# A change to a kernel

A Trainium2 kernel in raw Bass. Each change is traced through the code before it is run; then its result is given, and at the end why.

## The inputs

From the reference program:

~~~python
D_MODEL = 1024
BATCH = 1
SEQ = 512
DEPTH = 1
CHUNK = 64
GMLP_BLOCK = 128
GMLP_GROUPS = 8
GMLP_WIDTH = D_MODEL
GMLP_GROUP_WIDTH = GMLP_WIDTH // GMLP_GROUPS
HEAD_DIM = 64
N_HEADS = D_MODEL // HEAD_DIM
N_KV_HEADS = 4
WINDOW = 128
WINDOW_CHUNKS = WINDOW // CHUNK
ATTN_WIDTH = N_HEADS * HEAD_DIM
KV_WIDTH = N_KV_HEADS * HEAD_DIM
IN_SPLITS = (GMLP_WIDTH, GMLP_WIDTH, ATTN_WIDTH, KV_WIDTH, KV_WIDTH, D_MODEL, D_MODEL)
IN_WIDTH = sum(IN_SPLITS)
N_GROUPS = 4
EXPERTS_PER_GROUP = 8
N_EXPERTS = N_GROUPS * EXPERTS_PER_GROUP
TOP_K = 2
D_EXPERT = D_MODEL // 2
EPS = 1e-6
NEG_INF = -1e30
kernel_name = "hybrid_gmlp_swa_hmoe_block"
_drawn_inputs = setup_inputs
def setup_inputs(seed: int = 0) -> dict:
    key = jax.random.key(seed)
    ks = jax.random.split(key, 24)
    f32 = jnp.float32
    L = DEPTH
    def nrm(k, shape, scale):
        return jax.random.normal(k, shape, f32) * scale
    return {
        "x": nrm(ks[0], (BATCH, SEQ, D_MODEL), 1.0),
        "norm_mix_g": 1.0 + nrm(ks[1], (L, D_MODEL), 0.02),
        "w_in": nrm(ks[2], (L, D_MODEL, IN_WIDTH), D_MODEL ** -0.5),
        "gate_bias": nrm(ks[3], (L, 2 * D_MODEL), 0.1),
        "gmlp_ln_g": 1.0 + nrm(ks[4], (L, GMLP_WIDTH), 0.02),
        "gmlp_ln_b": nrm(ks[5], (L, GMLP_WIDTH), 0.02),
        "gmlp_w_s": nrm(ks[6], (L, GMLP_GROUPS, GMLP_BLOCK, GMLP_BLOCK), 0.5 * GMLP_BLOCK ** -0.5),
        "gmlp_b_s": 1.0 + nrm(ks[7], (L, GMLP_GROUPS, GMLP_BLOCK), 0.1),
        "attn_sinks": nrm(ks[8], (L, N_HEADS), 0.5),
        "w_branch_a": nrm(ks[9], (L, GMLP_WIDTH, D_MODEL), GMLP_WIDTH ** -0.5),
        "w_branch_b": nrm(ks[10], (L, ATTN_WIDTH, D_MODEL), ATTN_WIDTH ** -0.5),
        "w_out": nrm(ks[11], (L, D_MODEL, D_MODEL), D_MODEL ** -0.5),
        "norm_ffn_g": 1.0 + nrm(ks[12], (L, D_MODEL), 0.02),
        "w_router_group": nrm(ks[13], (L, D_MODEL, N_GROUPS), D_MODEL ** -0.5),
        "b_router_group": nrm(ks[14], (L, N_GROUPS), 0.01),
        "w_router_expert": nrm(ks[15], (L, D_MODEL, N_EXPERTS), D_MODEL ** -0.5),
        "b_router_expert": nrm(ks[16], (L, N_EXPERTS), 0.01),
        "w_gate": nrm(ks[17], (L, N_EXPERTS, D_MODEL, D_EXPERT), D_MODEL ** -0.5),
        "w_up": nrm(ks[18], (L, N_EXPERTS, D_MODEL, D_EXPERT), D_MODEL ** -0.5),
        "w_down": nrm(ks[19], (L, N_EXPERTS, D_EXPERT, D_MODEL), D_EXPERT ** -0.5),
        "norm_final_g": 1.0 + nrm(ks[20], (D_MODEL,), 0.02),
    }
def setup_inputs(seed=0):
    import zlib
    import numpy as np
    out = dict(_drawn_inputs(seed))
    spreads = {}
    factors = {'gmlp_ln_g': 3.913,
     'gmlp_ln_b': 4.912,
     'attn_sinks': 3.509,
     'b_router_group': 4.166,
     'b_router_expert': 3.314,
     'norm_final_g': 2.95}
    for name, (base, spread) in spreads.items():
        noise = np.random.default_rng([zlib.crc32(name.encode()), seed]).standard_normal(out[name].shape)
        drawn = base * np.exp(spread * noise) if base else spread * noise
        out[name] = __import__('jax').numpy.asarray(drawn.astype(out[name].dtype))
    for name, factor in factors.items():
        out[name] = (out[name] * factor).astype(out[name].dtype)
    return out
~~~

## The kernel

This version passes the check below. Parts that the changes do not touch are left out, as marked.

~~~python
from collections import namedtuple
from contextlib import ExitStack
import numpy as np
import concourse.bass as bass
from concourse import mybir
F32 = mybir.dt.float32
F32R = mybir.dt.float32r
BF16 = mybir.dt.bfloat16
F16 = mybir.dt.float16
I32 = mybir.dt.int32
ALU = mybir.AluOpType
ACT = mybir.ActivationFunctionType
AX = mybir.AxisListType
P = 128
# ... lines 15 to 18 left out
def build_block(nc, x, norm_mix_g, w_in, gate_bias, gmlp_ln_g, gmlp_ln_b, gmlp_w_s, gmlp_b_s,
                attn_sinks, w_branch_a, w_branch_b, w_out, norm_ffn_g, w_router_group,
                b_router_group, w_router_expert, b_router_expert, w_gate, w_up, w_down,
                norm_final_g, out):
    _, SEQ, D = x.shape
    TT = SEQ // P
    KT = D // P
# ... lines 26 to 28 left out
    HD = D // H
# ... lines 30 to 33 left out
    NE = w_router_expert.shape[2]
    EPG = NE // NG
    DE = w_gate.shape[3]
    FT = DE // P
# ... lines 38 to 44 left out
    FIXED = 4
    SORTED = NE - FIXED
    LIGHT = 12
    LIGHT_ROWS = ROWS // 2
    HEAVY = SORTED - LIGHT
# ... lines 50 to 60 left out
    ROW_JUMPS = [(p, PLACE_ROW[p] - PLACE_ROW[p - 1] - (ROWS if p <= HEAVY else LIGHT_ROWS)) for p in range(1, SORTED)]
# ... lines 62 to 64 left out
    def at(name, shape, dt, kb):
        return nc.alloc_sbuf_tensor_at(name, shape, dt, offset=base + int(kb * KB))
# ... lines 67 to 79 left out
    gate_bs = at("gate_bs", [P, GROUPS, P], F32, 92)
    branch_a = at("branch_a", [P, KT, SEQ], F32, 80)
    x_tok = at("x_tok", [P, TT, D], F32, 96)
    xn_tok = at("xn_tok", [P, TT, D], F32, 112)
    spT_hi = at("spT_hi", [P, KT, SEQ], F32R, 96)
    spT_lo = at("spT_lo", [P, KT, SEQ], F32R, 112)
    mgT_hi = at("mgT_hi", [P, KT, SEQ], F32R, 96)
    mgT_lo = at("mgT_lo", [P, KT, SEQ], F32R, 112)
    raw = [at(f"raw{b}", [P, 2048], F32, 128 + 8 * b) for b in range(2)]
    whi = [at(f"whi{b}", [P, 2048], F32R, 144 + 8 * b) for b in range(2)]
    wlo = [at(f"wlo{b}", [P, 2048], F32R, 160 + 8 * b) for b in range(2)]
    kT = at("kT", [P, 2, SEQ], F32, 176)
    probs = [at(f"probs{b}", [P, REP, P], F32, 184 + 2 * b) for b in range(2)]
    va_even = at("va_even", [P, TT, KVW], F32, 188)
    probsT = [at(f"probsT{b}", [P, REP, P], F32, 192 + 2 * b) for b in range(2)]
    merged = at("merged", [P, SEQ], F32, 202)
    wsT = at("wsT", [P, GROUPS, P], F32, 198)
    alibi = at("alibi", [P, 2 * REP, P], F32, 202)
    va_odd = at("va_odd", [P, TT - 1, KVW], F32, 206)
    gbuf = [at(f"gbuf{b}", [P, SEQ], F32, 214 + 2 * b) for b in range(2)]
    vec_rows = at("vec_rows", [5 * KT, P], F32, 214)
    ident = at("ident", [P, P], F32, 218)
    small = at("small", [P, 220], F32, 218.5)
    R = [at(f"R{u}", [P, 8 * DE], F32, kb) for u, kb in enumerate((0, 32, 48, 64, 16, 80, 144, 160))]
    first_gate = at("first_gate", [P, 8 * DE], F32, 8)
    ninth = at("ninth", [P, 8 * DE], F32, 112)
    gate_rest = at("gate_rest", [P, 2 * DE], F32, 200)
    first_down = [at(f"first_down{half}", [P, 4 * DE], F32, kb) for half, kb in enumerate((24, 136))]
    hn = at("hn", [P, TT, KT, P], F32, 96)
    hn_lo = at("hn_lo", [P, TT, KT, P], F32R, 96)
    hn_hi = at("hn_hi", [P, TT, KT, P], F32R, 112)
    hg = at("hg", [P, TT, KT, P], F32, 128)
# ... lines 112 to 117 stand in the diff
    ffn_g = at("ffn_g", [P, D], F32, 192)
    w_router = at("w_router", [P, KT, NR], F32, 196)
    squares = at("squares", [P, 512], F32, 216)
    logits = at("logits", [P, TT, NR], F32, 198)
    b_router = at("b_router", [P, NR], F32, 198.5625)
    onehot = at("onehot", [P, TT, 2 * P], F32R, 192)
    onehotT = [at(f"onehotT{b}", [P, SEQ], F32R, kb) for b, kb in enumerate((196, 206))]
# ... lines 125 to 132 stand in the diff
    final_g = at("final_g", [P, D], F32, 208)
    result = at("result", [P, TT, D], F32, 32)
    square_of = at("square_of", [P, 8, 512], F32, 0)
    taken = [0]
    def col(n):
        taken[0] += n
        assert taken[0] <= 220
        return small[:, taken[0] - n:taken[0]]
    mix_g, gate_b, ffn_gT, final_gT, sinks = col(KT), col(2 * KT), col(KT), col(KT), col(2 * REP)
    mean_sq, rstd, root_work = col(TT), col(TT), col(TT)
    ln_stats, ln_mv = col(TT * 12), col(TT * 2)
    neg_max, sink_e, denom = ([col(REP) for _ in range(2)] for _ in range(3))
    eps_col, x_root = col(1), col(TT)
    w_first, w_second, row_both = col(TT), col(TT), col(2 * TT)
    row_first, row_second = row_both[:, 0:TT], row_both[:, TT:2 * TT]
    row_weight = [col(1) for _ in range(2)]
    half_sq = ln_stats[:, 0:2 * TT]
    room = [208.0]
    def temp(name, shape, dt=F32):
        n = int(np.prod(shape[1:])) * (2 if dt == BF16 else 4) / KB
        room[0] += n
        assert room[0] <= 213
        return at(name, shape, dt, room[0] - n)
    em, rank, beyond = (temp(f"route{i}", [P, TT, NE]) for i in range(3))
    sel, cand = (temp(f"route_p{i}", [P, 2, TT, NE]) for i in range(2))
    picked = at("picked", [P, TT, NE], BF16, 205)
    spaced_iota = at("spaced_iota", [P, 2 * P], F32, 204)
    spaced_row = at("spaced_row", [P, NE], BF16, 198.75)
    expert_iota = temp("expert_iota", [P, NE])
    first_row = temp("first_row", [P, NE])
    tiles_ov, scan_a, scan_b, delta, count, place, base_row, cap = (temp(f"route_e{i}", [P, NE]) for i in range(8))
    route_t = temp("route_t", [P, 8 * TT])
    r4 = [route_t[:, i * TT:(i + 1) * TT] for i in range(8)]
# ... lines 166 to 181 left out
    hn_rows = nc.dram_tensor("hn_rows", [SEQ + 1, D], F32, kind="Internal").ap()
    ctx = ExitStack()
    with ctx:
# ... lines 185 to 187 left out
        bank = low_banks + [by_side[:, side, :] for side in range(2)] + high_banks
        def sem(name):
            return ctx.enter_context(nc.semaphore(name))
# ... lines 191 to 254 left out
        va_psum, va_ready = sem("va_psum"), sem("va_ready")
        sv_done, sp_ready = sem("sv_done"), sem("sp_ready")
        alibi_ready, scores_done, scores_read, negmax_ready = (
            sem(n) for n in ("alibi_ready", "scores_done", "scores_read", "negmax_ready"))
        exp_done, probs_ready, turned, probsT_ready = (
            sem(n) for n in ("exp_done", "probs_ready", "turned", "probsT_ready"))
        pv_done, att_ready, merged_ready, h_ready = (
            sem(n) for n in ("pv_done", "att_ready", "merged_ready", "h_ready"))
        dve_step = sem("dve_step")
        hsq_summed, hg_ready, hgT_psum, hgT_a, hgT_b, rstd_ready = (
            sem(n) for n in ("hsq_summed", "hg_ready", "hgT_psum", "hgT_a", "hgT_b", "rstd_ready"))
        hn_hi_ready, hn_lo_ready = sem("hn_hi_ready"), sem("hn_lo_ready")
        router_scaled, logits_done, hgT_c = sem("router_scaled"), sem("logits_done"), sem("hgT_c")
        logits_ready = sem("logits_ready")
        route_sub, route_exp, picked_ready, choices_spread, ranks_done, routed = (
            sem(n) for n in ("route_sub", "route_exp", "picked_ready", "choices_spread", "ranks_done", "routed"))
        slot_loaded = [sem(f"slot_loaded{s}") for s in range(4)]
        up_ahead, down_ahead = sem("up_ahead"), sem("down_ahead")
        over_slot_loaded = [sem(f"over_slot_loaded{s}") for s in range(4)]
        over_pair_free = sem("over_pair_free")
        Line = namedtuple("Line", "row_step onehot_ready pack_done pack_a pack_b gate_done up_done silu_ready rows_ready "
                          "rows_turned actT_ready y_left down_done y_hi_ready y_lo_ready weights_turned "
                          "row_weight_ready onehotT_ready spread_done h_added")
        main = Line(*(sem(name) for name in Line._fields))
        over = Line(*(sem("over_" + name) for name in Line._fields))
        ysq_summed, y_gained, out_stored = sem("ysq_summed"), sem("y_gained"), sem("out_stored")
        final_g_psum, final_g_ready = sem("final_g_psum"), sem("final_g_ready")
        y_mean_ready, y_root_ready = sem("y_mean_ready"), sem("y_root_ready")
        y_rstd_ready, last_spread = sem("y_rstd_ready"), sem("last_spread")
        result_low, result_high = sem("result_low"), sem("result_high")
        ranks_read, first_weights = sem("ranks_read"), sem("first_weights")
        hn_ready, hn_stored, masks_ready = (sem(n) for n in ("hn_ready", "hn_stored", "masks_ready"))
# ... lines 287 to 293 stand in the diff
            if c < Q:
                if c % 2 == 0:
                    eng.wait_ge(half_used, c // 2 + 1)
                else:
                    eng.wait_ge(act_tile_done, 4 * (c // 2 + 1))
            elif c < GA:
                eng.wait_ge(act_tile_done, 8 + 2 * (c - Q + 1))
            elif c < WO:
                if (c - GA) % 2 == 0:
                    eng.wait_ge(act_tile_done, 28 + (c - GA) + 2)
                else:
                    eng.wait_ge(dve_tile_done, (c - GA) + 1)
            elif c % 2 == 0:
                eng.wait_ge(half_used, 3 + (c - WO) // 2)
            else:
                eng.wait_ge(dve_tile_done, 16 + 4 * ((c - WO) // 2 + 1))
        PACK_BANKS = (2, 3, 7, 4)
        def packs_done(line, g):
            return 4 * g - 6 if line is main else 4 * g
        SPREAD_BANKS = ((2, 3, 5, 6), (7, 0, 1, 2))
        FINAL = ((0, 0, 2), (0, 1, 3), (0, 2, 0), (0, 3, 1), (1, 0, 7), (1, 1, 4), (1, 2, 5), (1, 3, 6))
        def experts_of(i):
            return 4 if i in QUAD_ROUNDS else 2
        steps = [(i, m, a) for i in range(ITERS) for m in range(3) for a in range(experts_of(i) // 2)]
        step_at = {key: k for k, key in enumerate(steps)}
        STEPS_DONE = len(steps)
        LAST_STEPS = (STEPS_DONE - 2, STEPS_DONE - 1)
        FINAL_TOKENS = ((0, 1), (1, 2), (2, 4))
# ... lines 322 to 328 stand in the diff
        def home(k, s):
            if (k, s) in ((NINTH_FROM, 1), (NINTH_TO, 0)):
                return ninth
            if NINTH_FROM < k < NINTH_TO:
                return R[(2 * k + s - 1) % 8]
            return R[0] if k == NINTH_FROM else R[1] if k == NINTH_TO else R[2 * slot_of(k) + s]
        LOADED = {k: slot_loaded[k] for k in range(4)}
        LOADED |= {4: up_ahead, 5: down_ahead, 6: slot_loaded[0], 7: slot_loaded[2], 8: slot_loaded[3], 9: up_ahead}
        LOADED |= {k: slot_loaded[slot_of(k)] for k in range(10, STEPS_DONE)}
        COUNT = dict(enumerate(FIRST_LOADED)) | {4: 80, 5: 112, 6: 80, 7: 64, 8: 64, 9: 64, 10: 64, 11: 64}
        def slots_of(i, m):
            ks = [step_at[i, m, a] for a in range(experts_of(i) // 2)]
            return [Slot(LOADED[k], sum(COUNT.get(q, 32) for q in range(k + 1) if LOADED[q] is LOADED[k]),
                         (home(k, 0), home(k, 1))) for k in ks]
        def over_slot(j, q, m):
            slot = (3 * q + m) % 4
            return [Slot(over_slot_loaded[slot], 32 * (3 * j + (3 * q + m) // 4 + 1), (R[2 * slot], R[2 * slot + 1]))]
        STEPS = 2 * CHUNKS
        def step_of(n):
            return n // CHUNKS, n % CHUNKS
        block = ctx.enter_context(nc.Block())
        @block.sync
        def _(sp):
            def load_unit(c):
                if c >= 2:
                    sp.wait_ge(hi_split, c - 1)
                    sp.wait_ge(lo_split, c - 1)
                for dst, src in units[c]:
                    sp.dma_start(dst, src).then_inc(unit_loaded[c % 2], 16)
            def flat(w, e):
                return w[0, e].rearrange("(p c) n -> p (c n)", p=P)
            def load_part(k, s, w, e, c0, c1):
                part = slice(c0 * DE, c1 * DE)
# ... lines 362 to 364 left out
            def load_step(slot, w, e0, e1, loaded=slot_loaded):
# ... lines 366 to 389 left out
                    sp.wait_ge(att_ready, STEPS)
                    sp.dma_start(h_tok[:, :, :], x[0].rearrange("(t p) d -> p t d", p=P)).then_inc(x_reloaded, 16)
                    for dst, src in ((ffn_g[:, :], norm_ffn_g[0].partition_broadcast(P)),
                                     (w_router[:, :, 0:NG], w_router_group[0].rearrange("(c p) n -> p c n", p=P)),
                                     (w_router[:, :, NG:NR], w_router_expert[0].rearrange("(c p) n -> p c n", p=P)),
                                     (b_router[:, 0:NG], b_router_group[0].partition_broadcast(P)),
                                     (b_router[:, NG:NR], b_router_expert[0].partition_broadcast(P))):
                        sp.dma_start(dst, src).then_inc(late_loaded, 16)
            sp.wait_ge(ident_made, 2)
            sp.dma_start(hn_rows[0:1, :].rearrange("o (a n) -> (o a) n", n=HD), ident[HD:HD + D // HD, 0:HD]).then_inc(hn_stored, 16)
            wait_unit_used(sp, WO - 2)
            sp.dma_start(first_gate[:, :], flat(w_gate, 0)).then_inc(slot_loaded[0], 16)
            sp.dma_start(first_down[0][:, :], flat(w_down, 0)[:, 0:4 * DE]).then_inc(slot_loaded[2], 16)
            sp.dma_start(R[0][:, 0:4 * DE], flat(w_up, 2)[:, 0:4 * DE]).then_inc(up_ahead, 16)
            load_unit(UNITS - 2)
            wait_unit_used(sp, WO - 1)
            sp.wait_ge(merged_ready, KT)
            load_step(1, w_up, 0, 1)
            load_unit(UNITS - 1)
            sp.dma_start(R[1][:, 0:6 * DE], flat(w_gate, 1)[:, 0:6 * DE]).then_inc(slot_loaded[0], 16)
            sp.dma_start(gate_rest[:, :], flat(w_gate, 1)[:, 6 * DE:8 * DE]).then_inc(slot_loaded[0], 16)
            sp.dma_start(R[1][:, 6 * DE:8 * DE], flat(w_down, 2)[:, 6 * DE:8 * DE]).then_inc(down_ahead, 16)
            sp.dma_start(R[5][:, :], flat(w_down, 1)).then_inc(slot_loaded[2], 16)
            wait_unit_used(sp, UNITS - 2)
            sp.dma_start(R[7][:, 0:4 * DE], flat(w_gate, 3)[:, 0:4 * DE]).then_inc(slot_loaded[3], 16)
            sp.dma_start(ninth[:, 0:4 * DE], flat(w_up, 3)[:, 0:4 * DE]).then_inc(up_ahead, 16)
            sp.wait_ge(dve_tile_done, 24)
            sp.dma_start(R[7][:, 4 * DE:8 * DE], flat(w_gate, 3)[:, 4 * DE:8 * DE]).then_inc(slot_loaded[3], 16)
            sp.dma_start(ninth[:, 4 * DE:8 * DE], flat(w_up, 3)[:, 4 * DE:8 * DE]).then_inc(up_ahead, 16)
            for t in range(TT):
                sp.wait_ge(hn_ready, t + 1)
                sp.dma_start(hn_rows[1 + t * P:1 + (t + 1) * P, :], hn[:, t, :, :].rearrange("p c q -> p (c q)")).then_inc(hn_stored, 16)
# ... lines 422 to 428 stand in the diff
                with sp.If(n_over > 0):
                    with sp.Fori(0, OV_PAIRS // 4) as j:
                        for q in range(4):
                            k = 4 * j + q
                            e0 = sp.value_load(ov_expert[0:1, bass.ds(2 * k, 1)], min_val=0, max_val=NE - 1)
                            e1 = sp.value_load(ov_expert[0:1, bass.ds(2 * k + 1, 1)], min_val=0, max_val=NE - 1)
                            sp.wait_ge(over_pair_free, 4 * j + (q + 1))
                            for m, w in enumerate((w_gate, w_up, w_down)):
                                load_step((3 * q + m) % 4, w, e0, e1, over_slot_loaded)
                    sp.wait_ge(over_pair_free, OV_PAIRS + 1)
            DONE = (main.gate_done, main.up_done, main.down_done)
            def ordered_expert(n):
                return sp.value_load(order[0:1, n:n + 1], min_val=0, max_val=NE - 1)
            sp.wait_ge(gate_half_done, 1)
            load_part(4, 0, w_up, 2, 4, 6)
            load_part(5, 0, w_down, 2, 0, 2)
            sp.wait_ge(gate_half_done, 2)
            load_part(4, 0, w_up, 2, 6, 8)
            load_part(5, 0, w_down, 2, 2, 4)
            sp.wait_ge(ordered, 1)
            quad = [ordered_expert(n) for n in range(4)]
            sp.wait_ge(main.gate_done, 1)
            load_part(5, 0, w_down, 2, 4, 6)
            load_part(6, 1, w_gate, quad[1], 0, 4)
            sp.wait_ge(up_half_done, 1)
            load_part(5, 1, w_down, 3, 0, 2)
            load_part(6, 0, w_gate, quad[0], 0, 2)
            sp.wait_ge(up_half_done, 2)
            load_part(5, 1, w_down, 3, 2, 4)
            load_part(6, 0, w_gate, quad[0], 2, 4)
            sp.wait_ge(main.up_done, 1)
            load_part(5, 1, w_down, 3, 4, 8)
# ... lines 461 to 482 left out
            load_part(10, 0, w_down, quad[0], 0, 4)
            load_part(10, 0, w_down, quad[0], 4, 8)
            sp.wait_ge(gate_half_done, 4)
            load_part(10, 1, w_down, quad[1], 0, 4)
            load_part(11, 0, w_down, quad[2], 0, 4)
            load_part(11, 1, w_down, quad[3], 0, 4)
            sp.wait_ge(main.gate_done, 3)
            load_part(10, 1, w_down, quad[1], 4, 8)
            load_part(11, 0, w_down, quad[2], 4, 8)
            load_part(11, 1, w_down, quad[3], 4, 8)
            for i in range(OVER_AT, ITERS):
# ... lines 494 to 497 left out
                for m, w in enumerate((w_gate, w_up, w_down)):
                    for a in range(n_e // 2):
# ... lines 500 to 507 left out
                        for part, (c0, c1, n0, n1) in enumerate(LAST_PARTS):
                            for s in range(4):
                                sp.dma_start(home(LAST_STEPS[s // 2], s % 2)[:, :]
                                             .rearrange("p (a c n) -> p a c n", a=1, c=FT)[:, :, c0:c1, n0 * 512:n1 * 512],
                                             w_down[0, bass.ds(chosen[s], 1), :, :]
# ... lines 513 to 520 left out
        def _(pool):
            pool.memset(ident[:, :], 0.0).then_inc(ident_made, 1)
            pool.wait_ge(ident_made, 1)
            pool.affine_select(out=ident[:, :], in_=ident[:, :], compare_op=ALU.not_equal, fill=1.0, base=0,
                               pattern=[[-1, P]], channel_multiplier=1).then_inc(ident_made, 1)
            pool.iota(dist_i[:, :], pattern=[[-1, P]], base=HD, channel_multiplier=1).then_inc(iota_made, 1)
            pool.wait_ge(att_ready, STEPS)
            pool.iota(row_iota[:, :], pattern=[[1, 2 * P]], base=0, channel_multiplier=0,
                      allow_small_or_imprecise_dtypes=True).then_inc(route_iotas_made, 1)
            pool.iota(expert_iota[:, :], pattern=[[1, NE]], base=0, channel_multiplier=0,
                      allow_small_or_imprecise_dtypes=True).then_inc(route_iotas_made, 1)
            pool.iota(first_row[:, :], pattern=[[ROWS, NE]], base=0, channel_multiplier=0,
                      allow_small_or_imprecise_dtypes=True).then_inc(route_iotas_made, 1)
            pool.iota(ov_iota[:, :], pattern=[[1, NE]], base=0, channel_multiplier=0,
                      allow_small_or_imprecise_dtypes=True).then_inc(route_iotas_made, 1)
            pool.iota(spaced_iota[:, :], pattern=[[int(SPACED), FIXED], [1, ROWS]], base=0, channel_multiplier=0,
                      allow_small_or_imprecise_dtypes=True).then_inc(route_iotas_made, 1)
            pool.iota(spaced_row[:, :], pattern=[[int(SPACED) // P, NE]], base=0, channel_multiplier=0,
                      allow_small_or_imprecise_dtypes=True).then_inc(route_iotas_made, 1)
            pool.memset(all_ones[:, :], 1.0).then_inc(route_iotas_made, 1)
            turns = place_at.rearrange("q (b j) -> q b j", b=RUNS)
            pool.iota(turns[:, :, 0:4], pattern=[[4, RUNS], [1, 4]], base=HEAVY, channel_multiplier=0,
                      allow_small_or_imprecise_dtypes=True).then_inc(route_iotas_made, 1)
            pool.iota(turns[:, :, 4:], pattern=[[HEAVY_RUN, RUNS], [1, HEAVY_RUN]], base=0, channel_multiplier=0,
                      allow_small_or_imprecise_dtypes=True).then_inc(route_iotas_made, 1)
            pool.wait_ge(route_iotas_made, 9)
            pool.affine_select(out=earlier[:, :], in_=all_ones[:, :], compare_op=ALU.is_gt, fill=0.0, base=0,
                               pattern=[[1, P]], channel_multiplier=-1).then_inc(route_iotas_made, 1)
            pool.iota(token_number[:, :], pattern=[[P, TT]], base=1, channel_multiplier=1,
                      allow_small_or_imprecise_dtypes=True).then_inc(route_iotas_made, 1)
            pool.iota(spaced_short[:, :], pattern=[[int(SPACED), FIXED], [1, ROWS]], base=0, channel_multiplier=0,
                      allow_small_or_imprecise_dtypes=True).then_inc(route_iotas_made, 1)
# ... lines 553 to 565 stand in the diff
        @block.tensor
        def _(pe):
            def idle_products(n):
                for _ in range(n):
                    pe.matmul(bank[3][:, 0:P], ident[:, :], ident[:, :], start=True, stop=True)
            def turn_x(pair):
                for t in (2 * pair, 2 * pair + 1):
                    pe.wait_ge(x_normed, t + 1)
                    for k in range(WIDE):
                        at_col = k // 2 * 2 * P + t % 2 * P
                        mm = pe.transpose(bank[4 + 2 * pair + k % 2][:, at_col:at_col + P], xn_tok[:, t, k * P:(k + 1) * P], ident[:, :])
                    if t % 2:
                        mm.then_inc(xnT_psum, 1)
                    if pair == 0:
                        idle_products(4 - t)
            pe.wait_ge(ident_made, 2)
            idle_products(14)
            pe.wait_ge(vecs_loaded, 16 * 4)
            pe.transpose(bank[0][:, 0:5 * KT], vec_rows[:, :], ident[0:5 * KT, 0:5 * KT]).then_inc(vecs_psum, 1)
            idle_products(2)
            turn_x(0)
            def three(dst, hi_w, lo_w, hi_x, lo_x, start, stop):
                pe.matmul(dst, hi_w, hi_x, start=start, stop=False)
                pe.matmul(dst, hi_w, lo_x, start=False, stop=False)
                return pe.matmul(dst, lo_w, hi_x, start=False, stop=stop)
            def wide_unit(c, kh, xT_hi, xT_lo, done, before_last=None):
                pe.wait_ge(lo_split, c + 1)
                w_h = whi[c % 2][:, :].rearrange("p (k n) -> p k n", k=WIDE)
                w_l = wlo[c % 2][:, :].rearrange("p (k n) -> p k n", k=WIDE)
                for t in range(TT):
                    if before_last and t == TT - 1:
                        before_last()
# ... lines 598 to 619 left out
            def first_unit():
# ... lines 621 to 623 left out
                def turn_upper(k):
                    for t in range(TT):
                        mm = pe.transpose(bank[4 + k][:, t * P:(t + 1) * P], xn_tok[:, t, (WIDE + k) * P:(WIDE + k + 1) * P],
                                          ident[:, :])
# ... lines 628 to 663 left out
            def attention_slot(s):
                if s < STEPS:
# ... lines 666 to 672 left out
                    for rr in range(2):
                        at_col = rr * 2 * P
                        for side in range(2):
                            rows = slice(side * HD, (side + 1) * HD)
                            for half in range(2):
                                mm = pe.matmul(by_side[half * HD:(half + 1) * HD, side, at_col + lo:at_col + P],
                                               qT[rows, pair * REP + 2 * half + rr, n * HD:(n + 1) * HD],
                                               kT[rows, pair, (n - 1) * HD + lo:(n + 1) * HD], start=True, stop=True)
# ... lines 681 to 692 left out
                if 2 <= s < STEPS + 2:
# ... lines 694 to 698 left out
                    for r in range(REP):
                        mm = pe.transpose(bank[5 + s % 2][0:P if n else HD, r * P:(r + 1) * P], probs[s % 2][:, r, keys], ident[:, :])
                    mm.then_inc(turned, 1)
            for c in range(ZV, Q):
# ... lines 703 to 706 left out
                if c == 1:
                    pe.wait_ge(consts_loaded, 16 * 6)
                    for g in range(GROUPS):
                        mm = pe.transpose(bank[6 + g // 4][:, (g % 4) * P:(g % 4 + 1) * P], ws_nat[:, g, :], ident[:, :])
# ... lines 711 to 714 left out
            for c in range(ZU, GA):
                for m in range(2):
                    g = 2 * (c - ZU) + m
                    act_tile(c, m, 20 + g)
                    if g == 0:
                        pe.wait_ge(wsT_ready, 1)
                        pe.wait_ge(act_tile_read, 20)
                        for j in range(2):
                            for t in range(TT):
                                mm = pe.transpose(bank[6 + j][:, t * P:(t + 1) * P], vaT[:, j, t * P:(t + 1) * P], ident[:, :])
                        mm.then_inc(va_psum, 1)
                        for j in range(2):
                            for t in range(TT - 1):
                                mm = pe.transpose(bank[4 + j][:, t * P:(t + 1) * P],
                                                  vaT[:, j, t * P + HD:(t + 1) * P + HD], ident[:, :])
# ... lines 730 to 760 left out
            def turn_h(t):
# ... lines 762 to 765 left out
                for c in range(KT):
                    mm = pe.transpose(bank[4 + 2 * (t % 2) + c // 4][:, (c % 4) * P:(c % 4 + 1) * P],
                                      h_tok[:, t, c * P:(c + 1) * P], ident[:, :])
# ... lines 769 to 782 left out
            for c in range(WO, UNITS):
                wide_unit(c, c % 2, mgT_hi, mgT_lo, dve_tile_done, turn_first_tiles if c == UNITS - 1 else None)
            pe.wait_ge(router_scaled, 1)
            route(0)
            turn_h(2)
            route(1)
            turn_h(3)
            route(2)
            route(3)
            def keep_warm(n):
                for _ in range(n):
                    pe.matmul(bank[4][:, :], ident[:, :], h_tok[:, 0, 0:512], start=True, stop=True)
            keep_warm(5)
            pe.wait_ge(route_iotas_made, 13)
            pe.wait_ge(picked_ready, 1)
            pe.wait_ge(h_ready, 2 * TT)
            for t in range(TT):
                dst = bank[5][:, t * NE:(t + 1) * NE]
                pe.matmul(dst, all_ones[:, :], spaced_row[:, :], start=True, stop=False)
                for tp in range(t + 1):
                    mm = pe.matmul(dst, earlier[:, :] if tp == t else all_ones[:, :],
                                   picked[:, tp, :], start=False, stop=(tp == t))
            mm.then_inc(ranks_done, 1)
            for t in range(TT):
                mm = pe.matmul(bank[6][:, 0:NE], all_ones[:, :], picked[:, t, :], start=(t == 0), stop=(t == TT - 1))
            mm.then_inc(ranks_done, 1)
            def number_rows(r, b):
                cols = slice(r % 2 * P, (r % 2 + 1) * P)
                for t in range(TT):
                    for k in range(2):
                        pe.wait_ge(masks_ready, 2 * TT * r + 2 * t + k + 1)
                        mm = pe.matmul(bank[b][:, 0:1], masks[:, k, t, cols], token_number[:, t:t + 1],
# ... lines 815 to 823 stand in the diff
                for c in range(KT):
                    for t in range(TT):
                        for part in (hn_hi, hn_lo):
                            mm = pe.matmul(bank[PACK_BANKS[c // 2]][:, (c % 2) * 2 * P:(c % 2 + 1) * 2 * P],
                                           part[:, t, c, :], onehot[:, t, :],
                                           start=(t == 0 and part is hn_hi), stop=(t == TT - 1 and part is hn_lo))
                    if c % 2 == 1:
                        mm.then_inc(line.pack_done, 1)
            def gather_half(n):
                for part in (hn_hi, hn_lo):
                    for t in range(TT):
                        mm = pe.matmul(bank[2 + n][:, :], onehot[:, t, P:2 * P],
                                       part[:, t, 4 * n:4 * n + 4, :].rearrange("p c q -> p (c q)"),
                                       start=(part is hn_hi and t == 0), stop=(part is hn_lo and t == TT - 1))
                mm.then_inc(main.pack_done, 1)
            def turn_gathered(n):
                pe.wait_ge((rows_left, rows_right)[n], 1)
                for c in range(4 * n, 4 * n + 4):
                    mm = pe.transpose(bank[2 + n][:, c % 4 * P:(c % 4 + 1) * P], rows[:, c * P:(c + 1) * P], ident[:, :])
                mm.then_inc((left_turned, right_turned)[n], 1)
            def project(line, slots, side, dst, done, packed=None, half_done=None, part_of=None, gathered=None, finer=False):
                for slot in slots:
                    pe.wait_ge(slot.loaded, slot.count)
                n_e = 2 * len(slots)
                w = P // n_e
                for c in range(KT):
                    if gathered is not None and c % 4 == 0:
                        pe.wait_ge(line.pack_b if c else line.pack_a, gathered)
                    if packed is not None and c % 2 == 0:
                        pe.wait_ge(line.pack_b if c // 2 % 2 else line.pack_a, packed + c // 4)
                    for s in range(n_e):
                        mm = pe.matmul(dst[s * w:(s + 1) * w, :], packT[:, side, c, s * w:(s + 1) * w],
                                       part_of(s, c) if part_of else slots[s // 2].tiles[s % 2][:, c * DE:(c + 1) * DE],
                                       start=(c == 0), stop=(c == KT - 1))
                    if half_done is not None and (c == KT // 2 - 1 or finer and c == KT // 4 - 1):
                        mm.then_inc(half_done, 1)
                mm.then_inc(done, 1)
            def first_gate_part(s, c):
                tile = first_gate if s == 0 else R[1] if c < 6 else gate_rest
                c = c - 6 if tile is gate_rest else c
                return tile[:, c * DE:(c + 1) * DE]
            def turn_weights(line, odd):
                for t in range(TT):
                    mm = pe.transpose(bank[7][:, t * P:(t + 1) * P], weight_a[:, t, odd * P:(odd + 1) * P], ident[:, :])
                mm.then_inc(line.weights_turned, 1)
            def turn_rows(line, i):
                pe.wait_ge(line.rows_ready, i + 1)
                for c in range(FT):
                    mm = pe.transpose(bank[4][:, c * P:(c + 1) * P], act_rows[:, c, :], ident[:, :])
                mm.then_inc(line.rows_turned, 1)
            def project_down(line, slots, i, added, half_done=None):
                pe.wait_ge(line.actT_ready, i + 1)
                for slot in slots:
                    pe.wait_ge(slot.loaded, slot.count)
                n_e = 2 * len(slots)
# ... lines 879 to 887 stand in the diff
                            for s in range(n_e):
                                w_s = slots[s // 2].tiles[s % 2][:, c * D:(c + 1) * D]
                                if i == s == 0:
                                    w_s = first_down[c // 2][:, c % 2 * D:(c % 2 + 1) * D]
                                mm = pe.matmul(bank[5 + n][s * w:(s + 1) * w, :], actT[:, c, s * w:(s + 1) * w],
                                               w_s[:, n * 512:(n + 1) * 512],
                                               start=(c == 0), stop=(c == FT - 1))
                            if c == FT - 1:
                                mm.then_inc(dones[n], 1)
                        if c == FT // 2 - 1:
                            mm.then_inc(half_done, 1)
                    return
                for n, done in enumerate(dones):
                    if added is not None:
                        pe.wait_ge(line.h_added, added + n)
                    for c in range(FT):
                        for s in range(n_e):
                            mm = pe.matmul(bank[5 + n][s * w:(s + 1) * w, :], actT[:, c, s * w:(s + 1) * w],
                                           slots[s // 2].tiles[s % 2][:, c * D + n * 512:c * D + (n + 1) * 512],
                                           start=(c == 0), stop=(c == FT - 1))
                    mm.then_inc(done, 1)
            def project_last_down(slots, part):
                pe.wait_ge(last_loaded[part], 64)
                w = P // 4
                c0, c1, n0, n1 = LAST_PARTS[part]
                for c in range(c0, c1):
                    for n, done in ((0, main.y_left), (1, main.down_done))[n0:n1]:
                        for s in range(4):
                            mm = pe.matmul(bank[5 + n][s * w:(s + 1) * w, :], actT[:, c, s * w:(s + 1) * w],
                                           slots[s // 2].tiles[s % 2][:, c * D + n * 512:c * D + (n + 1) * 512],
                                           start=(c == 0), stop=(c == FT - 1))
                        if c == FT - 1:
# ... lines 920 to 931 left out
            def start_final(j):
                n, t, b = FINAL[j]
                pe.matmul(bank[b][:, :], ident[:, :], h_tok[:, t, n * 512:(n + 1) * 512], start=True, stop=False)
# ... lines 935 to 941 left out
            def fill(n, b=3):
                pe.matmul(bank[b][:, 0:n], ident[:, :], h_tok[:, 0, 0:n], start=True, stop=True)
# ... lines 944 to 1029 left out
            for k in range(KT):
                mm = pe.matmul(bank[1 if k < 4 else 4][:, (k % 4) * P:(k % 4 + 1) * P],
                               final_gT[:, k:k + 1].to_broadcast([P, P]), ident[:, :], start=True, stop=True)
# ... lines 1033 to 1071 left out
        def _(act):
# ... lines 1073 to 1237 left out
            def copy_rows(n):
                act.wait_ge(main.pack_done, n + 1)
                act.activation(rows[:, n * 512:(n + 1) * 512], bank[2 + n][:, :], ACT.Copy).then_inc((rows_left, rows_right)[n], 1)
            def copy_turned(r, n, b):
                act.wait_ge((left_turned, right_turned)[n], r + 1)
# ... lines 1243 to 1342 left out
        def _(dve):
# ... lines 1344 to 1706 left out
            def sort_experts():
# ... lines 1708 to 1710 left out
                then(dve.tensor_tensor(sort_cmp[:, :, :], delta[:, rest].unsqueeze(1).to_broadcast([P, SORTED, SORTED]),
                                       delta[:, rest].unsqueeze(2).to_broadcast([P, SORTED, SORTED]), ALU.is_gt))
                then(dve.tensor_reduce(place[:, rest], sort_cmp[:, :, :], AX.X, ALU.add))
                then(dve.tensor_tensor(order_cmp[:, :, :], place[0:1, rest].unsqueeze(1).to_broadcast([1, SORTED, SORTED]),
                                       place_at[:, 0:SORTED].unsqueeze(2).to_broadcast([1, SORTED, SORTED]), ALU.is_equal))
                then(dve.tensor_tensor(order_cmp[:, :, :], order_cmp[:, :, :],
                                       expert_iota[0:1, rest].unsqueeze(1).to_broadcast([1, SORTED, SORTED]), ALU.mult))
                then(dve.tensor_reduce(ov_id[:, 0:SORTED], order_cmp[:, :, :], AX.X, ALU.add))
                dve.tensor_copy(order[:, 0:SORTED], ov_id[:, 0:SORTED]).then_inc(ordered, 1)
                dve.wait_ge(ordered, 1)
# ... lines 1721 to 1789 left out
            def copy_right(r, b):
                dve.wait_ge(right_turned, r + 1)
# ... lines 1792 to 1895 left out
_INS = ["x", "norm_mix_g", "w_in", "gate_bias", "gmlp_ln_g", "gmlp_ln_b", "gmlp_w_s", "gmlp_b_s",
        "attn_sinks", "w_branch_a", "w_branch_b", "w_out", "norm_ffn_g", "w_router_group",
        "b_router_group", "w_router_expert", "b_router_expert", "w_gate", "w_up", "w_down",
# ... lines 1899 to 1913 left out
~~~

## The check

Each version is built for the chip and then run in the instruction-level simulator with its race detector on. The run must end, and the outputs must be finite and agree with the reference within bounds. A version can fail by a data race, a semaphore race, a deadlock, NaN or inf, wrong values, a read of memory that it has not written, or a refusal by the build. The simulator fills memory that was never written with NaN and refuses most reads of bytes that still belong to an earlier tile. The race detector takes semaphore waits and drains, with what follows from them, as order. Queue order serves between TensorE's matmuls and transposes, except in the row-tile case below; on another engine it does not order a compute instruction's write after an earlier compute instruction's read, whatever the distance. It also counts as data races, when nothing orders them, two engines on one PSUM bank and 32-partition quadrant, reads included; two matmuls from different row tiles of one tiling mode into one bank and quadrant; and two Pool instructions in which different Q7 cores both read or both write the same 16 partitions, the cores being counted from each operand's start partition. A wait on an engine's compute instruction covers its earlier compute instructions. Most reads of SBUF or PSUM bytes last written under another tensor's name are refused, padding included.

## Change 1, to the kernel above

~~~diff
--- before.py
+++ after.py
@@ -112,6 +112,7 @@
     hgT = [at(f"hgT{j}", [P, KT, 2 * P], F32, 144 + 8 * j) for j in range(2)]
     packT = at("packT", [P, 2, KT, P], F32, 128)
     rows = at("rows", [P, KT * P], F32, 132)
+    second_rows = at("second_rows", [P, KT * P], F32, 192)
     y_hi = at("y_hi", [P, D], F32R, 136)
     y_lo = at("y_lo", [P, D], F32R, 140)
     h_tok = at("h_tok", [P, TT, D], F32, 176)
@@ -125,8 +126,8 @@
     silu_g = at("silu_g", [P, DE], F32, 200)
     actT = at("actT", [P, FT, P], F32, 200)
     act_rows = at("act_rows", [P, FT, P], F32, 202)
-    sort_cmp = at("sort_cmp", [P, SORTED, SORTED], F32, 192)
-    order_cmp = at("order_cmp", [1, SORTED, SORTED], F32, 192)
+    sort_cmp = at("sort_cmp", [P, SORTED, SORTED], F32, 196)
+    order_cmp = at("order_cmp", [1, SORTED, SORTED], F32, 196)
     weight_b = at("weight_b", [P, 2 * P], F32, 205)
     row_iota = at("row_iota", [P, 2 * P], F32, 213)
     weight_a = at("weight_a", [P, TT, 2 * P], F32, 214)
@@ -287,7 +288,7 @@
         tokens_summed, row_token_ready, rows_landed = (sem(n) for n in ("tokens_summed", "row_token_ready", "rows_landed"))
         rows_left, rows_right, left_turned, right_turned = (
             sem(n) for n in ("rows_left", "rows_right", "left_turned", "right_turned"))
-        ordered, spare_loaded = sem("ordered"), sem("spare_loaded")
+        ordered, second_landed = sem("ordered"), sem("second_landed")
         gate_half_done, up_half_done, down_half_done = (sem(f"{name}_half_done") for name in ("gate", "up", "down"))
         last_loaded = [sem(f"last_loaded{c}") for c in range(4)]
         def wait_unit_used(eng, c):
@@ -322,7 +323,7 @@
         LAST_PARTS = ((0, 2, 0, 2), (2, 4, 0, 1), (2, 3, 1, 2), (3, 4, 1, 2))
         assert STEPS_DONE % 4 == 0
         NINTH_FROM, NINTH_TO = 4, 9
-        FIRST_LOADED = (48, 32, 32, 48)
+        FIRST_LOADED = (48, 32, 48, 48)
         Slot = namedtuple("Slot", "loaded count tiles")
         def slot_of(k):
             return k if k < NINTH_FROM else (k - 1) % 4
@@ -422,7 +423,7 @@
             sp.wait_ge(logits_done, TT)
             sp.dma_start(R[6][:, :], flat(w_gate, 2)).then_inc(slot_loaded[3], 16)
             sp.wait_ge(row_token_ready, 2)
-            sp.dma_start(first_down[1][:, :], flat(w_down, 0)[:, 4 * DE:8 * DE]).then_inc(spare_loaded, 16)
+            sp.dma_start(first_down[1][:, :], flat(w_down, 0)[:, 4 * DE:8 * DE]).then_inc(slot_loaded[2], 16)
             def load_overflow():
                 sp.wait_ge(routed, 1)
                 n_over = sp.value_load(ov_count[0:1, 0:1], min_val=0, max_val=OV_TILES)
@@ -553,13 +554,13 @@
             pool.iota(row_short[:, :], pattern=[[1, P]], base=0, channel_multiplier=0,
                       allow_small_or_imprecise_dtypes=True).then_inc(route_iotas_made, 1)
             def fetch_rows(r):
-                if r:
-                    pool.wait_ge(left_turned, r)
-                    pool.wait_ge(right_turned, r)
+                if r == 2:
+                    pool.wait_ge(left_turned, 1)
+                    pool.wait_ge(right_turned, 1)
                 pool.wait_ge(row_token_ready, r + 1)
-                pool.indirect_dma_start(out=rows[:, :], out_offset=None, in_=hn_rows[:, :],
+                pool.indirect_dma_start(out=(second_rows if r == 1 else rows)[:, :], out_offset=None, in_=hn_rows[:, :],
                                         in_offset=bass.IndirectOffsetOnAxis(ap=row_token[:, r:r + 1], axis=0)
-                                        ).then_inc(rows_landed, 16)
+                                        ).then_inc(second_landed if r == 1 else rows_landed, 16)
             pool.wait_ge(hn_stored, 16 * (TT + 1))
             for r in range(3):
                 fetch_rows(r)
@@ -815,9 +816,10 @@
                                        start=(t == k == 0), stop=(t == TT - 1 and k == 1))
                 mm.then_inc(tokens_summed, 1)
             def turn_fetched(r, n, b):
-                pe.wait_ge(rows_landed, 16 * (r + 1))
+                source = second_rows if r == 1 else rows
+                pe.wait_ge(second_landed if r == 1 else rows_landed, 32 if r == 2 else 16)
                 for c in range(4 * n, 4 * n + 4):
-                    mm = pe.transpose(bank[b][:, c % 4 * P:(c % 4 + 1) * P], rows[:, c * P:(c + 1) * P], ident[:, :])
+                    mm = pe.transpose(bank[b][:, c % 4 * P:(c % 4 + 1) * P], source[:, c * P:(c + 1) * P], ident[:, :])
                 mm.then_inc((left_turned, right_turned)[n], 1)
             def gather_rows(line, g):
                 pe.wait_ge(line.onehot_ready, g)
@@ -879,9 +881,7 @@
                 w = P // n_e
                 dones = line.y_left, line.down_done
                 if half_done is not None:
-                    if i == 0:
-                        pe.wait_ge(spare_loaded, 16)
-                    else:
+                    if i:
                         pe.wait_ge(line.h_added, added + 1)
                     for c in range(FT):
                         for n in range(2):
~~~

### Trace

1. Hunks, in order.
 - New `second_rows`, [P, KT*P] F32 at 192: 1024 × 4 B = 4 KiB, bytes 192 to 196.
 - `sort_cmp` and `order_cmp` move from 192 to 196.
 - Semaphore `spare_loaded` goes and `second_landed` comes; the total is unchanged.
 - `FIRST_LOADED[2]` goes from 32 to 48.
 - The `first_down[1]` load now raises `slot_loaded[2]`.
 - `fetch_rows`: r=1 lands in `second_rows` and raises `second_landed`; only r=2 waits on the turned semaphores, at 1 instead of 2.
 - `turn_fetched`: source and wait chosen by r.
 - `project_down`: the wait on `spare_loaded` is removed for i == 0.

2. Legality of the fetch. `second_rows` has the shape, dtype and SBUF space of `rows`, and the gather is still issued from GpSimd, which the Trainium skill's DMA page assigns to indirect transfers. The transposes read 128 F32 columns from SBUF, as they do from `rows`. All 128 partitions are written by the gather, under the name `second_rows`, before any transpose reads them, provided the wait is right.

3. The landed counts, run by hand. r=0: +16 on `rows_landed`; PE waits 16. r=1: +16 on `second_landed`; PE waits 16. r=2: +16 on `rows_landed`, total 32; PE waits 32. Can the r=2 increments meet the r=0 wait? Pool issues r=2 only after `pool.wait_ge(left_turned, 1)` and `right_turned` 1, which PE raises after it has passed `rows_landed` 16. They cannot. The r=0 and r=1 gathers may now be in flight together, but each has its own semaphore, as the DMA page asks when it warns about two DMAs sharing one.

4. Reuse of `rows` by r=2. The earlier reads of `rows` are the r=0 transposes. `left_turned` and `right_turned` at 1 stand on the last transpose of each half, so both halves have been read. The r=1 transposes no longer touch `rows`, so waiting for 2 is not needed for them.

5. `rows` lies at 132 to 136, and `packT`, [P, 2, KT, P] F32, at 128 to 136. Its side 1 is exactly those bytes. Does an earlier r=2 gather overwrite a live side 1? The copies that write `packT` are left out. In the former code the r=2 gather was gated by the turned semaphores at 2 and by `row_token_ready` 3. A copy of r=1 into side 1 also starts only once r=1 is turned, so unless `row_token_ready` 3 came late it would already have collided with that gather; if it comes late, `pool.wait_ge(row_token_ready, r + 1)` still holds the gather back. A copy of r=0 into side 1 would likewise have met the former r=1 gather, which was gated by turned 1 and `row_token_ready` 2. The likely arrangement is side 0 for these rounds, and the relaxation then takes nothing away.

6. Does r=1 start before its indices or source are ready? `row_token_ready` at 2 is still waited for, and `pool.wait_ge(hn_stored, 16 * (TT + 1))` precedes the loop, so all 5 stores to `hn_rows` have landed.

7. Former tenants of 192 to 196 include `probsT` (192 to 196), `ffn_g` (192 to 196) and `onehot` (4 × 256 × 4 B = 4 KiB, 192 to 196). `probsT` ended before the `ffn_g` load, which sits behind `att_ready` STEPS. The consumer of `ffn_g` is not printed. If it feeds `hn`, the `hn_ready` and `hn_stored` waits put its reads before the gather.

8. `onehot` is the serious neighbour. If it is written between the r=1 gather and the r=1 transposes, the result is a race or wrong values. Its printed readers are `gather_rows` and `gather_half`, the latter reading `onehot[:, t, P:2 * P]` for a round after the three fetched ones. DVE has `copy_right(r, b)`, beginning `dve.wait_ge(right_turned, r + 1)`; for r=1 that waits for 2, and PE's earlier left half is covered as well. An `onehot` built after that copy is ordered. The place of the build among DVE's instructions is left out, so this remains a residual risk.

9. Moving the sort buffers. SORTED is 32 − 4 = 28, so `sort_cmp` takes 28 × 28 × 4 = 3136 B, 196 to 199.0625. It no longer meets `second_rows`, which could otherwise be overwritten by the sort while live. The new neighbours include `w_router` (1152 B, 196 to 197.125), `onehotT[0]` (2 KiB, 196 to 198), `logits` (576 B from 198), `b_router` (to about 198.70) and `spaced_row` (64 B from 198.75). `silu_g` and `gate_rest` begin at 200, clear of it.

10. Are these dead at the sort? PE reads `spaced_row` in the rank products into bank 5; `mm.then_inc(ranks_done, 1)` follows, and the count products into bank 6 follow that. The sort compares `delta`, whose making is left out; if it rests on the second `ranks_done`, the reads of `spaced_row` are covered. PE issues its `route` calls, the users of the router weights, before those products. `logits` and `b_router` belong to the choice that produces `picked`, although a later reader for the weights is not printed.

11. `onehotT[0]` is for spreading results. It must not be filled before the sort and read after it. Inside the sort, the writes and reductions are chained by `then`, and the end is `.then_inc(ordered, 1)` with `dve.wait_ge(ordered, 1)`, so a later fill by DVE finds the reads finished. The fill itself is not printed. `order_cmp` again shares the start of `sort_cmp`, as before.

12. The weight count. The increments on `slot_loaded[2]` for k=2 are `first_down[0]` 16, `R[5]` 16 and `first_down[1]` 16: 48, equal to the new constant. `slots_of(0, 2)` gives 48. For k=7, 48 + 64 = 112; for k=11, 48 + 64 + 64 = 176. `slots_of` forms these sums from `COUNT`, so the later waits follow the extra 16 by themselves.

13. Could another increment meet the wait for 48? The next user is k=7, with tiles `R[5]` and `R[6]`. `R[5]` holds expert 1's down weights, which k=2 reads. `R[6]` holds expert 2's gate weights, which k=3 reads. If PE ran round 1's gate before round 0's down, an early k=7 load could help meet 48; but the same load could have helped meet the former 32, so a fault of that form would not be new. The k=7 loads lie in left-out lines.

14. The removed wait. `project_down` for i=0 still runs `pe.wait_ge(slot.loaded, slot.count)` before any product, so `first_down[1]` has landed before c=2 reads it. Its issue still waits for `row_token_ready` 2, and its bytes 136 to 144 do not meet 192 to 196. The `else` became `if i:`, so the wait on `h_added` for later rounds is kept.

15. Deadlock. r=0 needs no turned semaphore, r=1 now needs less than before, and r=2 needs only r=0's turns. The queue of Pool gathers has no new dependency, and `first_down[1]` was already required before the first down product. No cycle appears.

16. Weighing: the counts agree, and the printed lifetimes separate. The riskiest new access is the r=1 gather into 192 to 196, closed on the reading side by `second_landed` 16 and against later DVE writes by `copy_right`'s wait on `right_turned`. What stays open is the unprinted place of the `onehot` and `onehotT` builds. The most likely failure would be a data race there, but the moved sort buffers suggest a consistent layout. The forecast is a pass.

Verdict before the run: it passes the check (chance of passing: 70 in 100).

### Result

The version passed the check. It also gave the right result on a Trainium2 chip.

## Why change 1 passed

A near version failed with a semaphore race:

~~~text
SemaphoreRace: PE (I-3559) waits for semaphore $242 rows_landed >= 16, which can be met by Pool (I-1202) (incremented it to 16) and also by Pool (I-1206) (incremented it to 32): on hardware the wait may pass after either.
~~~

From that version to this one:

~~~diff
--- before.py
+++ after.py
@@ -289,5 +289,5 @@
         rows_left, rows_right, left_turned, right_turned = (
             sem(n) for n in ("rows_left", "rows_right", "left_turned", "right_turned"))
-        ordered, spare_loaded = sem("ordered"), sem("spare_loaded")
+        ordered, second_landed = sem("ordered"), sem("second_landed")
         gate_half_done, up_half_done, down_half_done = (sem(f"{name}_half_done") for name in ("gate", "up", "down"))
         last_loaded = [sem(f"last_loaded{c}") for c in range(4)]
@@ -324,5 +324,5 @@
         assert STEPS_DONE % 4 == 0
         NINTH_FROM, NINTH_TO = 4, 9
-        FIRST_LOADED = (48, 32, 32, 48)
+        FIRST_LOADED = (48, 32, 48, 48)
         Slot = namedtuple("Slot", "loaded count tiles")
         def slot_of(k):
@@ -424,5 +424,5 @@
             sp.dma_start(R[6][:, :], flat(w_gate, 2)).then_inc(slot_loaded[3], 16)
             sp.wait_ge(row_token_ready, 2)
-            sp.dma_start(first_down[1][:, :], flat(w_down, 0)[:, 4 * DE:8 * DE]).then_inc(spare_loaded, 16)
+            sp.dma_start(first_down[1][:, :], flat(w_down, 0)[:, 4 * DE:8 * DE]).then_inc(slot_loaded[2], 16)
             def load_overflow():
                 sp.wait_ge(routed, 1)
@@ -561,5 +561,5 @@
                 pool.indirect_dma_start(out=(second_rows if r == 1 else rows)[:, :], out_offset=None, in_=hn_rows[:, :],
                                         in_offset=bass.IndirectOffsetOnAxis(ap=row_token[:, r:r + 1], axis=0)
-                                        ).then_inc(rows_landed, 16)
+                                        ).then_inc(second_landed if r == 1 else rows_landed, 16)
             pool.wait_ge(hn_stored, 16 * (TT + 1))
             for r in range(3):
@@ -818,5 +818,5 @@
             def turn_fetched(r, n, b):
                 source = second_rows if r == 1 else rows
-                pe.wait_ge(rows_landed, 16 * (r + 1))
+                pe.wait_ge(second_landed if r == 1 else rows_landed, 32 if r == 2 else 16)
                 for c in range(4 * n, 4 * n + 4):
                     mm = pe.transpose(bank[b][:, c % 4 * P:(c % 4 + 1) * P], source[:, c * P:(c + 1) * P], ident[:, :])
@@ -882,7 +882,5 @@
                 dones = line.y_left, line.down_done
                 if half_done is not None:
-                    if i == 0:
-                        pe.wait_ge(spare_loaded, 16)
-                    else:
+                    if i:
                         pe.wait_ge(line.h_added, added + 1)
                     for c in range(FT):
~~~

The place most open to failure was the landing count of the gathers. `fetch_rows` now waits for `left_turned` and `right_turned` only at r == 2, so the r=0 and r=1 gathers have no wait on a turn between them and can be in flight together.

The near version had both raise `rows_landed`, and PE waited with `pe.wait_ge(rows_landed, 16 * (r + 1))`. Its message says that `rows_landed >= 16` can be met by Pool I-1202 (to 16) and also by Pool I-1206 (to 32); these are likely the r=0 and r=1 gathers. The DMA skill page gives the rule: two DMAs in flight must not share a semaphore on which the earlier one alone is awaited, since the later one's early engine completions can fill the earlier one's count.

Here `.then_inc(second_landed if r == 1 else rows_landed, 16)` separates them, and PE waits with `second_landed if r == 1 else rows_landed, 32 if r == 2 else 16`. The r=2 gather raises `rows_landed` to 32 only after `pool.wait_ge(left_turned, 1)` and its right twin, which PE raises after passing 16. In the kernel before the change, `if r:` with waits for `left_turned` and `right_turned` at r kept each gather behind the turns of the one before.

The load of `first_down[1]` moved to `slot_loaded[2]`, where `FIRST_LOADED` counts 16 + 16 + 16 = 48.

The trace in hindsight. The forecast was right. Step 3 decided it: separate counts for r=0 and r=1, and r=2 held back until r=0 is turned. Steps 12 and 14 recount to 48 and keep the landing wait for the first down product. Step 9's list of new neighbours leaves out `wsT`, which is printed at 198 to 202. Steps 5, 7, 8, 10, 11 and 13 rested in part on left-out lines: the copies into `packT`, the reader of `ffn_g`, the builds of `onehot` and `onehotT`, the making of `delta`, the later readers of the router buffers, and the k=7 loads. The simulator's pass reports no race among these on the path it ran; the order of the unprinted lines is still not shown in the code.

To carry over. When a second buffer lets two DMAs overlap that a wait used to separate, check that they no longer raise one semaphore on which the first alone is awaited, and that any later DMA on the shared one starts only after the earlier wait has passed or after the increments which that wait counted.
